# A change to a kernel

A Trainium2 kernel in raw Bass. Each change is traced through the code before it is run; then its result is given, and at the end why.

## The inputs

From the reference program:

~~~python
D_MODEL = 1024
BATCH = 1
SEQ = 256
DEPTH = 2
N_MIXERS = 2
N_LAYERS_A = (DEPTH + 1) // 2
N_LAYERS_B = DEPTH // 2
A_HEADS = 4
A_QK_DIM = D_MODEL // (2 * A_HEADS)
A_V_DIM = D_MODEL // A_HEADS
A_CHUNK = 128
A_HQ = A_HEADS * A_QK_DIM
A_HV = A_HEADS * A_V_DIM
A_IN_COLS = 2 * A_HQ + 2 * A_HV + 2 * A_HEADS
B_HEADS = 8
B_HEAD_DIM = D_MODEL // (2 * B_HEADS)
B_V_DIM = 2 * B_HEAD_DIM
B_ROT_DIM = B_HEAD_DIM // 4
ROPE_THETA = 500000.0
Q_BLOCK = 128
B_IN_COLS = 3 * D_MODEL
N_EXPERTS = 16
N_GROUPS = 4
EXPERTS_PER_GROUP = N_EXPERTS // N_GROUPS
TOP_K = 2
D_EXPERT = 512
MOE_BLOCK = 128
EPS = 1e-6
RW_HEADS = 8
RW_HEAD = 64
RW_DIM = RW_HEADS * RW_HEAD
RW_LORA_W = 64
RW_LORA_A = 64
RW_LORA_G = 128
RW_SPLITS = [RW_DIM, 2 * RW_DIM, 3 * RW_DIM, 3 * RW_DIM + RW_LORA_W,
             3 * RW_DIM + RW_LORA_W + RW_LORA_A]
SG_GROUPS = 4
SG_CHUNK = 128
SG_GROUP_DIM = 128
SG_DIM = SG_GROUPS * SG_GROUP_DIM
AB_IN_DIM = AB_SHIFT_DIM + 2 * SG_DIM
MLA_HEADS = 16
def setup_inputs(seed=0):
    out = dict(first_inputs(seed))
    for name, value in second_inputs(seed + 1).items():
        if name != "x":
            out[name + "_2"] = value
    return out
def setup_inputs(seed=0):
    import zlib
    import numpy as np
    out = dict(_drawn_inputs(seed))
    spreads = {}
    factors = {'a_h_norm': 3.146,
     'b_q_norm': 5.425,
     'b_k_norm': 7.773,
     'b_lam_k1': 2.699,
     'b_lam_k2': 3.351,
     'b_o_norm': 3.678,
     'rw_w2_2': 8.0,
     'rw_a0_2': 2.877,
     'rw_k_k_2': 8.0,
     'rw_k_a_2': 4.887,
     'rw_gn_g_2': 8.0,
     'rw_gn_b_2': 7.707,
     'sg_ln_g_2': 8.0,
     'sg_ln_b_2': 8.0,
     'sg_b_2': 2.749,
     'mla_q_norm_2': 8.0,
     'mla_kv_norm_2': 8.0,
     'moe_b_group_2': 8.0,
     'moe_b_expert_2': 8.0}
    for name, (base, spread) in spreads.items():
        noise = np.random.default_rng([zlib.crc32(name.encode()), seed]).standard_normal(out[name].shape)
        drawn = base * np.exp(spread * noise) if base else spread * noise
        out[name] = jnp.asarray(drawn.astype(out[name].dtype))
    for name, factor in factors.items():
        out[name] = (out[name] * factor).astype(out[name].dtype)
    return out
~~~

## The kernel

This version passes the check below. Parts that the changes do not touch are left out, as marked.

~~~python
from contextlib import ExitStack, contextmanager
import math
import numpy as np
import concourse.bass as bass
from concourse import mybir
F32 = mybir.dt.float32
I32 = mybir.dt.int32
ALU = mybir.AluOpType
ACT = mybir.ActivationFunctionType
AX_X = mybir.AxisListType.X
P = 128
D = 1024
KT = D // P
S = 256
# ... lines 15 to 24 left out
ALPHA = 4 ** 0.25
# ... lines 26 to 108 left out
def stage(nc, tag, names):
    names = names.split()
    with ExitStack() as held:
        sems = [held.enter_context(nc.semaphore(f"{tag}_{n}", num=STAGE_SEM0 + i)) for i, n in enumerate(names)]
        with nc.Block() as block:
            yield (block, *sems)
        nc.all_engine_barrier(sems_to_clear=range(STAGE_SEM0, STAGE_SEM0 + len(names)))
# ... lines 116 to 139 left out
        self.X = sb("X", [P, KT, S])
        self.H = sb("H", [P, KT, S])
        self.big = sb("scratch", [P, NBUF * BUF])
        self.B = [self.big[:, i * BUF:(i + 1) * BUF] for i in range(NBUF)]
        self.PS = ctx.enter_context(nc.psum_tensor("PS", [P, 8, BANK], F32))
        self.vec = sb("vec", [P, NVEC])
        self.mod = sb("mod", [P, 96])
# ... lines 147 to 162 left out
        at, _ = VCOL[name]
# ... lines 164 to 172 left out
        _, a, b = self.plan[u].shape
# ... lines 174 to 197 left out
def project(C, tag, tiles, units, evict, on="act", nb=4, loads=(), late={}, late_evict=None,
# ... lines 199 to 202 left out
    for i, (u, _, _, _) in enumerate(tiles):
        if u is not None:
            last_of[u] = i
    with stage(nc, tag, "chain summed evicted late_evicted aside reply landed") as (
            block, chain, summed, evicted, late_evicted, aside, reply, landed):
        @block.sync
        def _(sp):
            for dst, src in loads:
                sp.dma_start(dst, src).then_inc(landed, 16)
            C.refill(sp, u0, units)
            if loads:
                sp.wait_ge(landed, 16 * len(loads))
        def gone(eng, i):
            if i in late:
                eng.wait_ge(late_evicted, sum(j in late for j in range(i + 1)))
            else:
                eng.wait_ge(evicted, sum(j not in late for j in range(i + 1)))
        @block.tensor
        def _(pe):
            seen = -1
            for i, (u, pairs, M, N) in enumerate(tiles):
# ... lines 224 to 230 left out
                if late.get(i) is not None:
                    gone(pe, late[i]) if late[i] >= 0 else pe.wait_ge(aside, -late[i])
# ... lines 233 to 236 left out
        def evictions(eng):
            for i, (u, _, M, N) in enumerate(tiles):
# ... lines 239 to 245 left out
                evict(eng, i, C.PS[0:M, i % nb, 0:N]).then_inc(evicted, 1)
        if on == "act":
            @block.scalar
            def _(act):
                evictions(act)
        else:
            @block.vector
            def _(dve):
                evictions(dve)
        if late or vector:
            @block.vector
# ... lines 257 to 265 stand in the diff
                if vector_end:
                    vector_end(dve, link, evicted)
    C.used += units
def cm_tiles(C, u, x, cols=None, m=P, kt=KT, at=0):
# ... lines 270 to 273 left out
def tm_tiles(C, u, x, kt=KT, cols=slice(None)):
    w = C.unit(C.used + u)
# ... lines 276 to 282 stand in the diff
    x = src if center is None else v(center)
    gb = min(2, groups)
    banks = groups // gb
# ... lines 286 to 293 stand in the diff
            @block.sync
            def _(sp):
                for dst, s in loads:
                    sp.dma_start(dst, s).then_inc(landed, 16)
                sp.wait_ge(landed, 16 * len(loads))
# ... lines 299 to 304 stand in the diff
                for b in range(banks):
                    dve.wait_ge(mean_sum, b + 1)
                    for i in range(steps):
                        j = b * gb * per + i * step
                        g = j // per
                        m = means[:, g:g + 2, :] if per == 1 else means[:, g:g + 1, :].to_broadcast([P, step, S])
                        nc.vector.scalar_tensor_tensor(x[:, j:j + step, :], m, -1.0 / n, src[:, j:j + step, :],
                                                       ALU.mult, ALU.add).then_inc(centered, 1)
                dve.wait_ge(centered, banks * steps)
            for b in range(banks):
                dve.wait_ge(root, b + 1)
# ... lines 316 to 320 left out
                if affine is None:
                    post(link, b)
                    continue
                for k in range(per):
                    nc.vector.scalar_tensor_tensor(affine[0][:, k, :], x[:, k, :], affine[1][:, k:k + 1], out[:, 0, :],
                                                   ALU.mult, ALU.mult).then_inc(scaled, 1)
        @block.scalar
        def _(act):
            for b in range(banks):
                for i in range(steps):
# ... lines 331 to 336 stand in the diff
                o, total = out[:, b * gb:b * gb + gb, :], sums[:, b * gb:b * gb + gb, :]
                act.wait_ge(square_sum, b + 1)
                bias = {} if eps is None else dict(bias=C.small[:, eps:eps + 1])
                nc.scalar.activation(o, total, ACT.Sqrt if by_root else ACT.Ln, scale=1.0 / n, **bias).then_inc(
                    root if by_root else logged, 1)
            if not by_root:
                for b in range(banks):
                    o = out[:, b * gb:b * gb + gb, :]
                    act.wait_ge(logged, b + 1)
                    nc.scalar.activation(o, o, ACT.Exp, scale=-0.5).then_inc(root, 1)
            if affine is not None:
                dst, _, bias = affine
                for k in range(per):
                    act.wait_ge(scaled, k + 1)
                    nc.scalar.activation(dst[:, k, :], dst[:, k, :], ACT.Identity, bias=bias[:, k:k + 1])
        @block.tensor
        def _(pe):
            if center is not None:
# ... lines 355 to 360 stand in the diff
            for b in range(banks):
                for g in range(b * gb, b * gb + gb):
                    for j in range(per):
                        tile = g * per + j
                        if tile % step == 0:
                            pe.wait_ge(squared, tile // step + 1)
# ... lines 367 to 373 stand in the diff
    def setup(link):
# ... lines 375 to 384 stand in the diff
    with stage(nc, "ada_start", "silu cleared") as (block, silu, cleared):
        @block.scalar
        def _(act):
            nc.scalar.activation(C.small[:, 8:16], C.v("c", 0, 8), ACT.Silu).then_inc(silu, 1)
        @block.vector
        def _(dve):
            nc.vector.memset(C.ada_ones[:, :], 0.0).then_inc(cleared, 1)
            nc.vector.memset(C.ada_win[:, :, :], 0.0).then_inc(cleared, 1)
            dve.wait_ge(silu, 1)
            dve.wait_ge(cleared, 2)
            nc.vector.memset(C.ada_ones[:, 31:32], 1.0)
            nc.vector.tensor_copy(C.ada_win[:, :, 31:32], C.small[:, 8:16].unsqueeze(2))
def ada_unit(C, pe, at, u, last_u=11):
# ... lines 398 to 409 left out
        last = C.nc.vector.tensor_scalar(acc, w[:, k, :], c, None, ALU.mult) if k == 0 else \
# ... lines 411 to 414 left out
def ada_finish(C, tag, l, units=0, first=0, n=12):
# ... lines 416 to 421 left out
            def _(sp):
                C.refill(sp, u0, units)
        @block.scalar
        def _(act):
            act.wait_ge(summed, 1)
            nc.scalar.copy(rows, C.PS[:, ADA_BANK, :]).then_inc(taken, 1)
        @block.tensor
        def _(pe):
            for u in range(units):
                ada_unit(C, pe, u0 + u, first + u, first + units - 1)
            pe.sem_inc(summed, 1) if not units else nc.tensor.transpose(
                C.PS[:, 0, 0:P], C.ident[:, :], C.ident[:, :]).then_inc(summed, 1)
            pe.wait_ge(taken, 1)
            for j in range(4):
                last = nc.tensor.transpose(C.PS[:, 1, j * P:(j + 1) * P], rows[:, j * P:(j + 1) * P], C.ident[:, :])
            last.then_inc(turned, 1)
        @block.vector
        def _(dve):
            link = linker(dve, chain)
            dve.wait_ge(turned, 1)
            got = C.PS[:, 1, :].rearrange("p (j g u) -> p u j g", g=4, u=32)[:, first:first + n]
            m = C.mod[:, 48 * l + 4 * first:48 * l + 4 * (first + n)]
            link(nc.vector.tensor_reduce(m.rearrange("p (u j) -> p u j", j=4), got, AX_X, ALU.add))
            nc.vector.tensor_tensor(m, m, C.v("b_ada", 48 * l + 4 * first, 4 * n), ALU.add)
# ... lines 446 to 450 left out
def add_alpha(C, dst):
    def evict(dve, i, ps):
        return C.nc.vector.scalar_tensor_tensor(dst[:, i, :], C.X[:, i, :], ALPHA, ps, ALU.mult, ALU.add)
    return evict
def attention(C, tag, items, scale, causal, maps, scores, values, combine, buf, mask):
# ... lines 456 to 458 left out
    W = maps * 2 * P
    E = [buf[:, i * W:(i + 1) * W].rearrange("p (m k) -> p m k", m=maps) for i in range(4)]
    at = 4 * W
    PT = [buf[:, at + i * 2 * P:at + (i + 1) * 2 * P].rearrange("p (b q) -> p b q", b=2) for i in range(2)]
    at += 4 * P
# ... lines 464 to 470 stand in the diff
        def _(pe):
# ... lines 472 to 483 stand in the diff
                    j = i - 3
                    pe.wait_ge(probs, j + 1)
                    if j >= 2:
                        pe.wait_ge(probs_T, j - 1)
                    for b in range(nks[j]):
                        last = nc.tensor.transpose(C.PS[:, 2 + j % 2, b * P:(b + 1) * P],
                                                   E[j % 4][:, 0, b * P:(b + 1) * P], C.ident[:, :])
# ... lines 491 to 504 left out
        def _(dve):
            mark, need = marker(dve, chain)
            for i in range(n + 2):
# ... lines 508 to 514 left out
                if j >= 0:
                    e, s = E[j % 4], sm[j % 4]
                    w = nks[j] * P
                    dve.wait_ge(expd, j + 1)
                    inverse = mark(nc.vector.reciprocal(s, s))
                if i < n:
                    if causal:
                        need(masked)
                    if i >= 4:
                        dve.wait_ge(expd, i - 3)
# ... lines 525 to 531 left out
                if i < n:
                    need(top)
                    nc.vector.tensor_scalar(mx[i % 4], mx[i % 4], -scale, None, ALU.mult).then_inc(limit, 1)
                if j >= 0 and maps == 2:
                    need(second)
                    nc.vector.scalar_tensor_tensor(e[:, 0, 0:w], e[:, 0, 0:w], s[:, 0:1], e[:, 1, 0:w],
                                                   ALU.mult, ALU.subtract).then_inc(probs, 1)
        @block.scalar
        def _(act):
            warm(C, ACT.Exp)
            for i in range(n + 4):
                if i < n:
                    act.wait_ge(limit, i + 1)
# ... lines 545 to 551 stand in the diff
                if 3 <= i < n + 3:
                    j = i - 3
                    act.wait_ge(transposed, j + 1)
                    if j >= 2:
                        act.wait_ge(pv_done, j - 1)
                    nc.scalar.copy(PT[j % 2][:, 0:nks[j], :],
                                   C.PS[:, 2 + j % 2, 0:nks[j] * P].rearrange("p (b q) -> p b q", q=P)).then_inc(probs_T, 1)
                if i >= 4:
                    j = i - 4
                    h, qb = items[j]
                    act.wait_ge(pv_done, j + 1)
                    _, M, _ = values(h, 0)[0]
                    parts = len(values(h, 0))
                    nc.scalar.copy(dest(h, qb), C.PS[0:M, 4 + j % 2, 0:parts * P].rearrange(
                        "p (b q) -> p b q", b=parts)).then_inc(out, 1)
def tiles3(x, j0=0, n=KT):
    return x[:, j0 * S:(j0 + n) * S].rearrange("p (j t) -> p j t", t=S)
def mlstm_loads(C):
    t, misc = C.t, C.B[4]
    return [(misc[:, 0:64].rearrange("p (k n) -> p k n", n=8),
# ... lines 572 to 576 left out
def mlstm(C):
# ... lines 578 to 591 left out
    tiles = cm_tiles(C, at[0], C.H) + cm_tiles(C, at[1], C.H) + tm_tiles(C, at[2], C.H) + tm_tiles(C, at[3], C.H) \
        + cm_tiles(C, at[4], C.H) + cm_tiles(C, at[5], C.H) \
        + [(None, [(wg[:, k, 4 * g:4 * g + 4], C.H[:, k, :]) for k in range(KT)], 4, S) for g in range(2)]
    def evict(act, i, ps):
# ... lines 596 to 602 left out
        if i < 20:
            return nc.scalar.activation(O[:, i - 12, :], ps, ACT.Sigmoid)
# ... lines 605 to 611 stand in the diff
            link(ada_fold(C, dve, link, at, FOLD[n % 2]))
            dve.sem_inc(C.freed(at), 1)
            dve.sem_inc(aside, 1)
    def add_up(n):
        def f(pe, aside, reply):
            u = 4 + n
            pe.wait_ge(aside, n + 1)
            nc.tensor.matmul(C.PS[0:32, ADA_BANK, :], C.ada_ones[:, 31 - u:63 - u], FOLD[n % 2],
                             start=(n == 0), stop=(u == 11)).then_inc(reply, 1)
        return f
    project(C, "ml_in", tiles, len(ML_UNITS), evict, vector=fold,
# ... lines 623 to 625 left out
    with stage(nc, "ml_gate", "chain abs_z log1p u_ready u_T") as (block, chain, abs_z, log1p, u_ready, u_T):
# ... lines 627 to 644 left out
        def _(act):
            act.wait_ge(abs_z, 1)
            nc.scalar.activation(tmp, tmp, ACT.Exp, scale=-1.0).then_inc(log1p, 1)
            act.wait_ge(log1p, 1)
            nc.scalar.activation(tmp, tmp, ACT.Ln, bias=1.0).then_inc(log1p, 1)
            act.wait_ge(u_ready, 2)
            nc.scalar.activation(emt, emt, ACT.Exp)
        @block.sync
        def _(sp):
            C.refill(sp, a0, 2)
        @block.tensor
        def _(pe):
            for x in range(2):
                ada_unit(C, pe, a0 + x, x)
            pe.wait_ge(u_ready, 1)
            for tt in range(TT):
                last = nc.tensor.transpose(C.PS[:, 0, 4 * tt:4 * tt + 4], u[:, tt * P:(tt + 1) * P], C.ident[0:4, 0:4])
            last.then_inc(u_T, 1)
# ... lines 663 to 666 left out
    with stage(nc, "ml_mix", "chain bcast clamped expd scored weighted summed taken") as (
            block, chain, bcast, clamped, expd, scored, weighted, summed, taken):
        @block.sync
        def _(sp):
            C.refill(sp, a0 + 2, 10)
# ... lines 672 to 700 left out
        def _(dve):
# ... lines 702 to 709 left out
            for h in range(4):
                d, w = Dm[h % 2], Wm[h % 2]
                dve.wait_ge(expd, h + 1)
# ... lines 713 to 729 left out
        def _(act):
            for h in range(4):
                act.wait_ge(clamped, h + 1)
                nc.scalar.activation(Dm[h % 2], Dm[h % 2], ACT.Exp).then_inc(expd, 1)
# ... lines 734 to 745 left out
def diff_attention_loads(C):
    m = C.B[9]
    return [(m[:, 0:P], C.const("rot_b")), (m[:, P:2 * P], C.const("causal_add")), (m[:, 256:258], C.const("inv_b")),
            (m[:, 1536:1792].bitcast(I32), C.t["positions"].to_broadcast([P, S])), (m[:, 1792:2048], C.row("lam"))]
def diff_attention(C):
# ... lines 751 to 760 left out
    tiles = sum([cm_tiles(C, u, C.H) for u in range(4)], []) + tm_tiles(C, 4, C.H) + tm_tiles(C, 5, C.H)
# ... lines 762 to 767 left out
        return nc.scalar.copy(V[:, tt, a * 512:(a + 1) * 512], ps)
    c1 = 6.28125
# ... lines 770 to 776 stand in the diff
        link(nc.vector.tensor_scalar(k, k, 12582912.0, None, ALU.subtract))
        for c in (c1, c2, c3):
# ... lines 779 to 786 left out
        dve.sem_inc(aside, 1)
        dve.wait_ge(aside, 2)
        nc.vector.tensor_scalar(lam[:, 4:5], lam[:, 2:3], lam[:, 3:4], LAM_INIT, ALU.subtract, ALU.add)
        nc.vector.tensor_scalar(C.small[:, 24:25], C.v("b_o_norm"), 1.0 - LAM_INIT, None, ALU.mult)
    def sines(act, aside):
        act.wait_ge(aside, 1)
        nc.scalar.activation(sin, ang, ACT.Sin)
        nc.scalar.activation(cos, k, ACT.Sin)
        nc.scalar.activation(lam[:, 2:4], lam[:, 0:2], ACT.Exp).then_inc(aside, 1)
# ... lines 796 to 807 left out
def norm_rope(C, tag, parts, rot, cos, sin):
    nc = C.nc
    chunks = []
    for n, (X, gain) in enumerate(parts):
# ... lines 812 to 816 left out
    with stage(nc, tag, "chain squared square_sum logged root normed scaled turned roped") as (
            block, chain, squared, square_sum, logged, root, normed, scaled, turned, roped):
        @block.tensor
        def _(pe):
            for c in range(n + 4):
                if c < n:
                    pe.wait_ge(squared, c + 1)
                    if c >= 4:
                        pe.wait_ge(logged, c - 3)
                    nc.tensor.matmul(two(c % 4), C.ones64[:, :], chunks[c][2], start=True, stop=True).then_inc(square_sum, 1)
# ... lines 827 to 833 left out
        def _(act):
            for x, _, sq, _ in chunks:
                nc.scalar.activation(sq, x, ACT.Square).then_inc(squared, 1)
            for half in (range(0, n // 2), range(n // 2, n)):
                for c in half:
                    act.wait_ge(square_sum, c + 1)
                    nc.scalar.activation(chunks[c][3], two(c % 4), ACT.Ln, bias=C.small[:, EPS_COL:EPS_COL + 1],
                                         scale=1.0 / 64).then_inc(logged, 1)
                for c in half:
                    act.wait_ge(logged, c + 1)
                    nc.scalar.activation(chunks[c][3], chunks[c][3], ACT.Exp, scale=-0.5).then_inc(root, 1)
        @block.gpsimd
        def _(pool):
            for c, (x, _, _, r) in enumerate(chunks):
                pool.wait_ge(normed, c + 1)
                nc.gpsimd.tensor_tensor(r, x, wide(cos), ALU.mult).then_inc(scaled, 1)
        @block.vector
        def _(dve):
            link = linker(dve, chain)
            for c in range(n + 2):
                if c < n:
                    x, gain, _, r = chunks[c]
                    dve.wait_ge(root, c + 1)
                    nc.vector.scalar_tensor_tensor(x, x, gain, r, ALU.mult, ALU.mult).then_inc(normed, 1)
                if c >= 2:
# ... lines 859 to 861 left out
                    dve.wait_ge(scaled, c - 1)
                    nc.vector.tensor_tensor(x, r, tmp, ALU.add).then_inc(roped, 1)
def mla_loads(C):
    m = C.B[9]
    return [(m[:, 0:P], C.const("rot_m")), (m[:, P:2 * P], C.const("causal_add")), (m[:, 256:512], C.const("cos_m")),
            (m[:, 512:768], C.const("sin_m"))]
def mla(C):
# ... lines 869 to 919 left out
    T = tiles3(C.B[7])
# ... lines 921 to 942 left out
    T = tiles3(C.B[0])
    project(C, "mla_out", cm_tiles(C, 0, O) + cm_tiles(C, 1, O), 2, add_alpha(C, T), on="dve",
            loads=cross_attention_loads(C))
# ... lines 946 to 948 left out
def cross_attention(C, tag, src, gain, bias):
    nc = C.nc
    M = tiles3(C.B[5])
# ... lines 952 to 966 left out
    with ExitStack() as held:
        mean_sum, centered, squared, square_sum, logged, root, scaled, normed = (
            held.enter_context(nc.semaphore(f"{tag}_ln_{n}")) for n in (
                "mean_sum", "centered", "squared", "square_sum", "logged", "root", "scaled", "normed"))
        def pe_means(pe, aside, reply):
            for j in range(KT):
                last = nc.tensor.matmul(means, C.ones[:, :], src[:, j, :], start=(j == 0), stop=(j == KT - 1))
            last.then_inc(mean_sum, 1)
        def pe_squares(pe, aside, reply):
            for j in range(KT):
                if j % 2 == 0:
# ... lines 978 to 984 stand in the diff
                                               src[:, j:j + 2, :], ALU.mult, ALU.add).then_inc(centered, 1)
            dve.wait_ge(centered, KT // 2)
            dve.wait_ge(root, 1)
            for j in range(KT):
                nc.vector.scalar_tensor_tensor(C.X[:, j, :], cen[:, j, :], gain[:, j:j + 1], r,
                                               ALU.mult, ALU.mult).then_inc(scaled, 1)
        def act_squares(act, aside):
            for j in range(0, KT, 2):
                act.wait_ge(centered, j // 2 + 1)
                nc.scalar.activation(sq[:, j:j + 2, :], cen[:, j:j + 2, :], ACT.Square).then_inc(squared, 1)
        def act_root(act, aside):
            act.wait_ge(square_sum, 1)
            nc.scalar.activation(r, squares, ACT.Ln, bias=C.small[:, LN_EPS_COL:LN_EPS_COL + 1], scale=1.0 / D).then_inc(logged, 1)
            act.wait_ge(logged, 1)
            nc.scalar.activation(r, r, ACT.Exp, scale=-0.5).then_inc(root, 1)
        def act_bias(act, aside):
            for j in range(KT):
                act.wait_ge(scaled, j + 1)
                nc.scalar.activation(C.X[:, j, :], C.X[:, j, :], ACT.Identity, bias=bias[:, j:j + 1]).then_inc(normed, 1)
        def pe_wait(pe, aside, reply):
            pe.wait_ge(normed, KT)
# ... lines 1006 to 1012 left out
    T = tiles3(C.B[0])
# ... lines 1014 to 1017 left out
        self.E, self.cap = E, CAP
        self.htok = C.B[6].rearrange("p (t d) -> p t d", t=TT)
        self.yacc = tiles3(C.B[7])
# ... lines 1021 to 1057 left out
def route(C, tag, M, X, hier):
    nc = C.nc
    E, G = M.E, 4
    per = E // G
# ... lines 1062 to 1075 left out
    mx, s1, s2, s3 = (take(1).rearrange("p t n -> p (t n)") for _ in range(4))
# ... lines 1077 to 1080 left out
    with stage(nc, tag, "chain logits sig chosen ranks ex") as (block, chain, logits, sig, chosen, ranks, ex):
# ... lines 1082 to 1101 left out
        def _(act):
# ... lines 1103 to 1111 left out
            if hier:
                act.wait_ge(ex, 1)
                nc.scalar.activation(ghot_in[:, 0:10], ghot_in[:, 0:10], ACT.Exp).then_inc(sig, 1)
# ... lines 1115 to 1179 left out
def list_left(C, M, link):
    nc, E = C.nc, M.E
    n = 3 * E
    o1 = lambda i: C.B[1][0:1, i * 96:i * 96 + n]
    live, before, key, hit, one = (o1(i) for i in range(5))
# ... lines 1185 to 1202 left out
def build_pick(nc, M, e, done):
# ... lines 1204 to 1210 left out
    last.then_inc(done, 1)
def gather(C, M, w, done):
# ... lines 1213 to 1218 left out
        last = nc.tensor.transpose(C.PS[0:w, 3, tt * P:(tt + 1) * P], M.pick_w[:, tt, 0:w], C.ident[:, :])
    last.then_inc(done, 1)
def take_gathered(C, M, w, done):
# ... lines 1222 to 1224 left out
    nc.scalar.copy(M.gT_next[0:w, :], C.PS[0:w, 3, 0:S]).then_inc(done, 1)
def row_product(C, x, ws, bank, col=slice(None)):
# ... lines 1227 to 1236 left out
        last = nc.tensor.transpose(C.PS[:, bank, f * P:f * P + w], M.act[0:w, f * P:(f + 1) * P], C.ident[0:w, 0:w])
# ... lines 1238 to 1242 left out
        last = nc.tensor.matmul(C.PS[:, bank, j * S:(j + 1) * S], M.yg[0:w, d * P:(d + 1) * P], gT[0:w, :],
                                start=True, stop=True)
    return last
def accumulate(C, M, q, bank, done):
    nc = C.nc
    y = M.yacc[:, 2 * q:2 * q + 2, :].rearrange("p j t -> p (j t)")
    nc.vector.tensor_tensor(y, y, C.PS[:, bank, :], ALU.add).then_inc(done, 1)
def experts(C, tag, M, sources):
    nc = C.nc
    E, u0 = M.E, C.used
# ... lines 1253 to 1255 left out
    with stage(nc, tag, names) as (block, picked, gathered, taken, gate_done, up_done, silu_done, act_ready, act_turned,
                                   actT_ready, down_done, y_taken, scattered, added, gT_moved, chain):
        @block.sync
        def _(sp):
            with sp.Fori(0, pairs - 1) as i:
                for j in range(6):
                    v = u0 + RING + j
                    src = sources[j // 2](2 * i + (2 + j % 2))
                    sp.wait_ge(C.slot_free[v % RING], i + v // RING)
                    sp.dma_start(C.unit(v), src).then_inc(C.slot_loaded[v % RING], 16)
            C.refill(sp, u0 + 6 * (pairs - 1), 6)
# ... lines 1267 to 1320 left out
        def _(dve):
# ... lines 1322 to 1324 left out
            nc.vector.memset(M.yacc, 0.0).then_inc(added, 1)
# ... lines 1326 to 1341 left out
def experts_left(C, tag, M, sources):
    nc = C.nc
    names = "gate_in up_in down_in picked gathered taken gate_done silu_done act_ready act_turned actT_ready down_done y_taken scattered added"
    with stage(nc, tag, names) as (block, gate_in, up_in, down_in, picked, gathered, taken, gate_done, silu_done, act_ready, act_turned,
# ... lines 1346 to 1354 left out
        def _(sp):
            def body(n):
                e = entry(sp, 1, n, M.E - 1)
                srcs = [s(e) for s in sources]
                sp.wait_ge(down_done, n + 1)
                for dst, src, loaded in zip(M.ow, srcs, (gate_in, up_in, down_in)):
                    sp.dma_start(dst, src).then_inc(loaded, 16)
            blocks(sp, body)
# ... lines 1363 to 1386 left out
        def _(act):
            def body(n):
                act.wait_ge(gathered, n + 1)
                take_gathered(C, M, 64, taken)
                act.wait_ge(gate_done, n + 1)
                nc.scalar.activation(M.sil[0:64, :], C.PS[0:64, 2, :], ACT.Silu).then_inc(silu_done, 1)
                act.wait_ge(act_turned, n + 1)
                nc.scalar.copy(M.actT[:, :, 0:64],
                               C.PS[:, 4, :].rearrange("p (f c) -> p f c", c=P)[:, :, 0:64]).then_inc(actT_ready, 1)
                act.wait_ge(down_done, n + 2)
                nc.scalar.copy(M.yg[0:64, :], C.PS[0:64, 5:7, :].rearrange("p b n -> p (b n)")).then_inc(y_taken, 1)
            blocks(act, body)
        @block.vector
        def _(dve):
            dve.sem_inc(added, 1)
            def body(n):
                e, first = entry(dve, 1, n, M.E - 1), entry(dve, 9, n, S - 64)
# ... lines 1404 to 1413 left out
                y = M.yacc.rearrange("p j t -> p (j t)")
                nc.vector.tensor_tensor(y, y, C.PS[:, 0:4, :].rearrange("p b n -> p (b n)"), ALU.add).then_inc(added, 1)
            blocks(dve, body)
def moe1(C, tag, l):
    t = C.t
    M = Moe(C, 16)
    route(C, tag + "r", M, C.H, False)
    gu = t["moe_w_gu"][l].rearrange("e (k p) n -> e p k n", p=P)
    dn = t["moe_w_down"][l].rearrange("e (k p) n -> e p k n", p=P)
# ... lines 1423 to 1435 stand in the diff
    route(C, tag + "r", M, C.X, True)
    v = lambda w: w[l].rearrange("e (k p) n -> e p k n", p=P)
    g, u, d = v(t["moe_w_gate_2"]), v(t["moe_w_up_2"]), v(t["moe_w_down_2"])
    src = (lambda e: g[e], lambda e: u[e], lambda e: d[e])
# ... lines 1440 to 1451 stand in the diff
    Hf = C.H[:, :, :].rearrange("p j t -> p (j t)")
    return [(W[:, 0:512].rearrange("p (g t) -> p g t", g=4), t["sg_ws_T"]), (W[:, 512:1024], C.row("sg_ln_g_2")),
            (W[:, 1024:1536], C.row("sg_ln_b_2")), (W[:, 1536:2048], C.row("sg_b_2")),
            (C.B[4][:, 1024:1152], C.const("key_le")),
# ... lines 1456 to 1462 stand in the diff
    PR = C.big[:, 0:14 * S].rearrange("p (j t) -> p j t", t=S)
    U = half(B[2], 0)
# ... lines 1465 to 1478 left out
    first_mix = len(tiles)
# ... lines 1480 to 1490 left out
    def shift(dve, link, j0, n, df):
        pr = PR[:, j0:j0 + n, :]
        nc.vector.tensor_tensor(df[:, :, 1:S], pr[:, :, 0:S - 1], pr[:, :, 1:S], ALU.subtract)
        link(nc.vector.tensor_scalar(df[:, :, 0:1], pr[:, :, 0:1], -1.0, None, ALU.mult))
        for j in range(n):
# ... lines 1496 to 1502 stand in the diff
        link(nc.vector.tensor_scalar(mean, mean, 1.0 / P, None, ALU.mult))
        link(nc.vector.tensor_tensor(z, z, full(mean), ALU.subtract))
        link(nc.vector.tensor_tensor(q3, z, z, ALU.mult))
        link(nc.vector.tensor_reduce(var, q3, AX_X, ALU.add))
        nc.vector.tensor_scalar(var, var, 1.0 / P, LN_EPS, ALU.mult, ALU.add).then_inc(aside, 1)
        dve.wait_ge(aside, 2)
        link(nc.vector.reciprocal(var, var))
        link(nc.vector.tensor_tensor(z, z, full(var), ALU.mult))
        both = lambda x: x.unsqueeze(1).to_broadcast([P, TT, 512])
        link(nc.vector.tensor_tensor(Z, Z, both(lng), ALU.mult))
# ... lines 1513 to 1518 stand in the diff
    def low_rank(act, aside):
        act.wait_ge(aside, 4)
        nc.scalar.activation(PR[0:64, 12, :], PR[0:64, 12, :], ACT.Tanh)
        nc.scalar.activation(PR[:, 13, :], PR[:, 13, :], ACT.Sigmoid)
    def mixed(link, i, ps):
        g, tt = divmod(i - first_mix, 2)
        c = slice(tt * P, (tt + 1) * P)
        link(nc.vector.tensor_tensor(q3[:, i - first_mix, :], ps, bs[:, g, :], ALU.add))
        return nc.vector.tensor_tensor(MIX[:, 4 + g, c], q3[:, i - first_mix, :], U[:, g, c], ALU.mult)
    def shifts(dve, link, evicted):
        for n in range(3):
# ... lines 1530 to 1536 stand in the diff
    LW, CS = half(B[4], 0), half(B[4], 1)
    tiles = [(None, [(w2[0:64, j * P:(j + 1) * P], PR[0:64, 12, :])], P, S) for j in range(4)] \
        + [(None, [(w2[64:128, j * P:(j + 1) * P], PR[64:128, 12, :])], P, S) for j in range(4)] \
        + [(None, [(g2[:, j * P:(j + 1) * P], PR[:, 13, :])], P, S) for j in range(4)]
    def evict(act, i, ps):
        if i < 4:
            return nc.scalar.activation(LW[:, i, :], ps, ACT.Sigmoid, bias=C.v("rw_w0_2", i))
        if i < 8:
            return nc.scalar.activation(A[:, i - 4, :], ps, ACT.Sigmoid, bias=C.v("rw_a0_2", i - 4))
        return nc.scalar.copy(G[:, i - 8, :], ps)
    KK, BV = half(B[5], 0), half(B[5], 1)
    K2, E = half(B[6], 0), half(B[6], 1)
    At, Bt, Kt, Rt = half(B[7], 0), half(B[7], 1), half(B[8], 0), half(B[8], 1)
    RN = half(B[8], 1)
# ... lines 1551 to 1557 stand in the diff
        link(nc.vector.memset(flat(E).rearrange("p (n c) -> p n c", c=RC)[:, :, 0:1], 0.0))
        dve.wait_ge(evicted, 4)
        link(nc.vector.tensor_scalar(LW, LW, -math.exp(-0.5), None, ALU.mult))
        link(nc.vector.tensor_tensor_scan(flat(CS), flat(E), flat(LW), 0.0, ALU.mult, ALU.add))
        nc.vector.tensor_tensor(LW, CS, LW, ALU.subtract)
        dve.wait_ge(evicted, 8)
# ... lines 1564 to 1575 left out
    with stage(nc, "rw_scale", "chain expd used bonus") as (block, chain, expd, used, bonus):
        @block.tensor
        def _(pe):
            for j in range(4):
                last = nc.tensor.matmul(C.PS[:, j // 2, (j % 2) * S:(j % 2 + 1) * S], C.ones64[:, :], E[:, j, :],
                                        start=True, stop=True)
            last.then_inc(bonus, 1)
        @block.scalar
        def _(act):
            nc.scalar.activation(At, LW, ACT.Exp).then_inc(expd, 1)
            nc.scalar.activation(Rt, CS, ACT.Exp).then_inc(expd, 1)
            nc.scalar.activation(Bt, CS, ACT.Exp, scale=-1.0).then_inc(expd, 1)
        @block.vector
        def _(dve):
            link = linker(dve, chain)
            dve.wait_ge(bonus, 1)
            link(nc.vector.tensor_tensor(BON, C.PS[:, 0:2, :].rearrange("p b (h t) -> p (b h) t", t=S), v, ALU.mult))
            dve.wait_ge(expd, 3)
            link(nc.vector.tensor_copy(PC, flat(Rt).rearrange("p (j c u) -> p j c u", j=4, u=RC)[:, :, :, RC - 1]))
            link(nc.vector.tensor_tensor(Kt, K2, Bt, ALU.mult))
            link(nc.vector.tensor_tensor(Bt, BV, Bt, ALU.mult))
            link(nc.vector.tensor_tensor(Rt, r, Rt, ALU.mult))
            link(nc.vector.scalar_tensor_tensor(At, At, -1.0, KK, ALU.mult, ALU.mult))
# ... lines 1599 to 1603 left out
        def _(pe):
            for n, (src, _) in enumerate(srcs):
                for tt in range(TT):
                    for j in range(4):
                        last = nc.tensor.transpose(C.PS[:, 2 * n + tt, j * P:(j + 1) * P], src[:, j, tt * P:(tt + 1) * P],
                                                   C.ident[:, :])
                last.then_inc(turned, 1)
        @block.scalar
        def _(act):
            for n, (_, dst) in enumerate(srcs):
                act.wait_ge(turned, n + 1)
                nc.scalar.copy(dst, C.PS[:, 2 * n:2 * n + 2, :])
# ... lines 1616 to 1629 left out
    for tb in range(TT):
# ... lines 1631 to 1676 left out
            def _(act):
                act.wait_ge(turned, 1)
                for hh in range(2):
                    nc.scalar.copy(X0[:, 4 * hh:4 * hh + 4, 0:64],
                                   C.PS[:, 2, :].rearrange("p (j c) -> p j c", c=P)[:, :, 64 * hh:64 * hh + 64])
                act.wait_ge(turned, 2)
                nc.scalar.copy(X0[:, :, 64:128], C.PS[:, 4, :].rearrange("p (i c) -> p i c", c=64))
        with stage(nc, f"rw_inv{tb}", "chain squared grown taken applied solved gturned") as (
                block, chain, squared, grown, taken, applied, solved, gturned):
            @block.tensor
            def _(pe):
                for n in range(3):
# ... lines 1689 to 1694 left out
                    last.then_inc(squared, 1)
# ... lines 1696 to 1711 left out
            def _(act):
                for n in range(3):
                    act.wait_ge(squared, n + 1)
# ... lines 1715 to 1803 left out
    def setup(link):
# ... lines 1805 to 1815 left out
    T = tiles3(B[0])
    project(C, "ab_out", cm_tiles(C, 0, MIX) + cm_tiles(C, 1, MIX), 2, add_alpha(C, T), on="dve",
            loads=cross_attention_loads(C))
# ... lines 1819 to 1846 left out
def two_blocks(nc, t, cnames, out):
    with ExitStack() as ctx:
        C = Chip(nc, t, ctx, cnames)
        C.plan = weight_plan(t)
        with stage(nc, "start", "landed") as (block, landed):
            @block.sync
            def _(sp):
                small = [(C.vec[:, :], t["vec"]), (C.ident[:, :], C.const("ident")), (C.ones[:, :], C.const("ones")),
                         (C.ones64[:, :], C.const("ones64")), (C.X[:, :, :], t["x_T"])] + mlstm_loads(C)
                for dst, src in small:
                    sp.dma_start(dst, src).then_inc(landed, 16)
                for v in range(RING):
                    C.load(sp, v)
                sp.wait_ge(landed, 16 * len(small))
            @block.vector
            def _(dve):
                for col, value in ((EPS_COL, EPS), (LN_EPS_COL, LN_EPS), (GN_EPS_COL, GN_EPS), (ONE_COL, 1.0)):
# ... lines 1864 to 1881 stand in the diff
            def _(sp):
                sp.dma_start(out, C.X[:, :, :]).then_inc(stored, 16)
                sp.wait_ge(stored, 16)
def column(a):
    return np.ascontiguousarray(np.asarray(a, np.float32).reshape(-1, P).T)
# ... lines 1887 to 1892 left out
        elif n in ("b_q_norm", "b_k_norm"):
# ... lines 1894 to 1936 left out
~~~

## The check

Each version is built for the chip and then run in the instruction-level simulator with its race detector on. The run must end, and the outputs must be finite and agree with the reference within bounds. A version can fail by a data race, a semaphore race, a deadlock, NaN or inf, wrong values, a read of memory that it has not written, or a refusal by the build. The simulator fills memory that was never written with NaN and refuses most reads of bytes that still belong to an earlier tile.

## Change 1, to the kernel above

~~~diff
--- before.py
+++ after.py
@@ -257,9 +257,7 @@
             def _(dve):
                 link = linker(dve, chain)
                 if vector:
-                    if loads:
-                        dve.wait_ge(landed, 16 * len(loads))
-                    vector(dve, link, evicted, aside, reply)
+                    vector(dve, link, evicted, aside, reply, landed)
                 for i in sorted(late):
                     dve.wait_ge(summed, i + 1)
                     late_evict(link, i, C.PS[0:tiles[i][2], i % nb, 0:tiles[i][3]]).then_inc(late_evicted, 1)
@@ -276,7 +274,7 @@
     return [(u, [(x[:, k, tt * P:(tt + 1) * P], w[:, k, cols]) for k in range(kt)], P, w[:, 0, cols].free_size())
             for tt in range(TT)]
 def norm(C, tag, src, groups, per, mat, n, eps, sq, out, post=None, affine=None, center=None, floor=None,
-         setup=None, loads=()):
+         setup=None, loads=(), before=None):
     nc = C.nc
     v = lambda x: x if len(x.shape) == 3 else x.rearrange("p (j t) -> p j t", t=S)
     src, sq = v(src), v(sq)
@@ -286,8 +284,8 @@
     by_root = floor is not None
     step = 2
     steps = per * gb // step
-    with stage(nc, tag, "chain mean_sum centered squared square_sum logged root scaled landed") as (
-            block, chain, mean_sum, centered, squared, square_sum, logged, root, scaled, landed):
+    with stage(nc, tag, "chain made mean_sum centered squared square_sum logged root scaled landed") as (
+            block, chain, made, mean_sum, centered, squared, square_sum, logged, root, scaled, landed):
         view = lambda b0: C.PS[:, b0:b0 + banks, :].rearrange("p b (h t) -> p (b h) t", t=S)
         sums, means = view(0), view(4)
         if loads:
@@ -299,6 +297,10 @@
         @block.vector
         def _(dve):
             link = linker(dve, chain)
+            if before is not None:
+                for j in range(groups * per):
+                    before(j).then_inc(made, 1)
+                dve.wait_ge(made, groups * per)
             if setup is not None:
                 setup(link)
             if center is not None:
@@ -331,6 +333,8 @@
                     j = b * gb * per + i * step
                     if center is not None:
                         act.wait_ge(centered, b * steps + i + 1)
+                    elif before is not None:
+                        act.wait_ge(made, j + step)
                     nc.scalar.activation(sq[:, j:j + step, :], x[:, j:j + step, :], ACT.Square).then_inc(squared, 1)
             warm(C, ACT.Sqrt if by_root else ACT.Ln)
             for b in range(banks):
@@ -355,6 +359,8 @@
                 for b in range(banks):
                     for g in range(b * gb, b * gb + gb):
                         for j in range(per):
+                            if before is not None:
+                                pe.wait_ge(made, g * per + j + 1)
                             last = nc.tensor.matmul(means[:, g, :], mat, src[:, g * per + j, :],
                                                     start=(j == 0), stop=(j == per - 1))
                     last.then_inc(mean_sum, 1)
@@ -367,7 +373,7 @@
                         last = nc.tensor.matmul(sums[:, g, :], mat, sq[:, tile, :],
                                                 start=(j == 0), stop=(j == per - 1))
                 last.then_inc(square_sum, 1)
-def modulated_norm(C, tag, gain, shift, scale, loads=()):
+def modulated_norm(C, tag, gain, shift, scale, loads=(), before=None):
     nc = C.nc
     a = C.small[:, 0:KT]
     r = C.B[1][:, 0:S]
@@ -375,10 +381,10 @@
         link(nc.vector.tensor_scalar(a, scale, 1.0, None, ALU.add))
         link(nc.vector.tensor_tensor(a, a, gain, ALU.mult))
     norm(C, tag, C.X[:, :, :], 1, KT, C.ones[:, :], D, EPS_COL, C.B[0], r.unsqueeze(1),
-         affine=(C.H[:, :, :], a, shift), setup=setup, loads=loads)
-def layer_norm(C, tag, src, g, b, loads=()):
+         affine=(C.H[:, :, :], a, shift), setup=setup, loads=loads, before=before)
+def layer_norm(C, tag, src, g, b, loads=(), before=None):
     norm(C, tag, src, 1, KT, C.ones[:, :], D, LN_EPS_COL, C.B[1], C.B[3][:, 0:S].unsqueeze(1),
-         affine=(C.X[:, :, :], g, b), center=C.B[2], loads=loads)
+         affine=(C.X[:, :, :], g, b), center=C.B[2], loads=loads, before=before)
 ADA_BANK = 7
 def ada_start(C):
     nc = C.nc
@@ -464,7 +470,9 @@
     mx = [buf[:, at + 2 * i:at + 2 * i + maps] for i in range(4)]
     sm = [buf[:, at + 8 + 2 * i:at + 8 + 2 * i + maps] for i in range(4)]
     nks = [(qb + 1 if causal else TT) for _, qb in items]
-    bank = lambda i, w0, w1: C.PS[:, 6 * (i % 2):6 * (i % 2) + maps, w0:w1]
+    first = ((0, 1, 6, 7), (0, 6))[maps - 1]
+    ahead = len(first)
+    bank = lambda i, w0, w1: C.PS[:, first[i % ahead]:first[i % ahead] + maps, w0:w1]
     with stage(nc, tag, "chain scored limit expd probs transposed probs_T pv_done out") as (
             block, chain, scored, limit, expd, probs, transposed, probs_T, pv_done, out):
         @block.tensor
@@ -472,12 +480,12 @@
             for i in range(n + 4):
                 if i < n:
                     h, qb = items[i]
-                    if i >= 2:
-                        pe.wait_ge(expd, i - 1)
+                    if i >= ahead:
+                        pe.wait_ge(expd, i - ahead + 1)
                     for m in range(maps):
                         pairs = scores(h, m, qb, nks[i])
                         for k, (lhsT, rhs) in enumerate(pairs):
-                            last = nc.tensor.matmul(C.PS[:, 6 * (i % 2) + m, 0:nks[i] * P], lhsT, rhs,
+                            last = nc.tensor.matmul(C.PS[:, first[i % ahead] + m, 0:nks[i] * P], lhsT, rhs,
                                                     start=(k == 0), stop=(k == len(pairs) - 1))
                     last.then_inc(scored, 1)
                 if 3 <= i < n + 3:
@@ -545,7 +553,7 @@
                     if i >= 4:
                         act.wait_ge(transposed, i - 3)
                     for m in range(maps):
-                        last = nc.scalar.activation(E[i % 4][:, m, 0:nks[i] * P], C.PS[:, 6 * (i % 2) + m, 0:nks[i] * P],
+                        last = nc.scalar.activation(E[i % 4][:, m, 0:nks[i] * P], C.PS[:, first[i % ahead] + m, 0:nks[i] * P],
                                                     ACT.Exp, bias=mx[i % 4][:, m:m + 1], scale=scale,
                                                     accum_out=sm[i % 4][:, m:m + 1])
                     last.then_inc(expd, 1)
@@ -605,7 +613,7 @@
         return nc.scalar.activation((gi, gf)[i - 20], ps, ACT.Identity, bias=C.v("b_if", i - 20)[0:4, :])
     fold_at = [C.used + i for i, x in enumerate(ML_UNITS) if x == "a"]
     FOLD = [C.B[7][:, i * 512:(i + 1) * 512] for i in range(2)]
-    def fold(dve, link, evicted, aside, reply):
+    def fold(dve, link, evicted, aside, reply, landed):
         for n, at in enumerate(fold_at):
             if n >= 2:
                 dve.wait_ge(reply, n - 1)
@@ -770,7 +778,7 @@
     c2 = float(np.float32(np.round((2 * math.pi - c1) * 2 ** 21) / 2 ** 21))
     c3 = float(np.float32(2 * math.pi - c1 - c2))
     half = float(np.nextafter(np.float32(math.pi), np.float32(0)))
-    def tables(dve, link, evicted, aside, reply):
+    def tables(dve, link, evicted, aside, reply, landed):
         link(nc.vector.tensor_copy(ang, posi))
         link(nc.vector.tensor_scalar(ang, ang, inv, None, ALU.mult))
         link(nc.vector.tensor_scalar(k, ang, 1 / (2 * math.pi), 12582912.0, ALU.mult, ALU.add))
@@ -978,7 +986,7 @@
                     pe.wait_ge(squared, j // 2 + 1)
                 last = nc.tensor.matmul(squares, C.ones[:, :], sq[:, j, :], start=(j == 0), stop=(j == KT - 1))
             last.then_inc(square_sum, 1)
-        def dve_norm(dve, link, evicted, aside, reply):
+        def dve_norm(dve, link, evicted, aside, reply, landed):
             dve.wait_ge(mean_sum, 1)
             for j in range(0, KT, 2):
                 nc.vector.scalar_tensor_tensor(cen[:, j:j + 2, :], means.unsqueeze(1).to_broadcast([P, 2, S]), -1.0 / D,
@@ -1423,13 +1431,10 @@
     src = (lambda e: gu[e, :, :, 0:512], lambda e: gu[e, :, :, 512:1024], lambda e: dn[e])
     experts(C, tag + "e", M, src)
     experts_left(C, tag + "o", M, src)
-    nc = C.nc
-    with stage(nc, tag + "x", "done") as (block, done):
-        @block.vector
-        def _(dve):
-            for k in range(KT):
-                nc.vector.scalar_tensor_tensor(C.X[:, k, :], M.yacc[:, k, :], C.mod[:, 48 * l + 40 + k:48 * l + 41 + k], C.X[:, k, :],
-                                               ALU.mult, ALU.add)
+    def close(k):
+        return C.nc.vector.scalar_tensor_tensor(C.X[:, k, :], M.yacc[:, k, :], C.mod[:, 48 * l + 40 + k:48 * l + 41 + k],
+                                                C.X[:, k, :], ALU.mult, ALU.add)
+    return close
 def moe2(C, tag, l):
     t = C.t
     M = Moe(C, 32)
@@ -1440,12 +1445,9 @@
     experts(C, tag + "e", M, src)
     experts_left(C, tag + "o", M, src)
     T = M.yacc
-    nc = C.nc
-    with stage(nc, tag + "x", "done") as (block, done):
-        @block.vector
-        def _(dve):
-            nc.vector.scalar_tensor_tensor(T, C.X[:, :, :], ALPHA, T, ALU.mult, ALU.add)
-    return T
+    def close(k):
+        return C.nc.vector.scalar_tensor_tensor(T[:, k, :], C.X[:, k, :], ALPHA, T[:, k, :], ALU.mult, ALU.add)
+    return T, close
 def mixer_ab_loads(C):
     t = C.t
     W, w2, g2 = C.B[3], C.B[7][:, 0:512], C.B[7][:, 512:1024]
@@ -1456,7 +1458,7 @@
             (w2[0:64, :], t["rw_w2_2"]), (w2[64:128, :], t["rw_a2_2"]), (g2, t["rw_g2_2"])] \
         + [(Hf[:, 1024 + i * P:1024 + (i + 1) * P], C.const(n))
            for i, n in enumerate(("rw_d", "rw_dT", "rw_oT", "rw_ltT", "rw_leT"))]
-def mixer_ab(C):
+def mixer_ab(C, close):
     nc, t = C.nc, C.t
     B = C.B
     half = lambda b, i: tiles3(b, 4 * i, 4)
@@ -1496,7 +1498,10 @@
             last = nc.vector.scalar_tensor_tensor(pr[:, j, :], df[:, j, :], C.v("ab_mu_2", j0 + j), pr[:, j, :],
                                                   ALU.mult, ALU.add)
         return last
-    def gate_norm(dve, link, evicted, aside, reply):
+    def gate_norm(dve, link, evicted, aside, reply, landed):
+        for k in range(KT):
+            close(k).then_inc(reply, 1)
+        dve.wait_ge(landed, 16 * len(mixer_ab_loads(C)))
         dve.wait_ge(evicted, 6)
         nc.vector.tensor_tensor(ws, ws, le.unsqueeze(1).to_broadcast([P, 4, P]), ALU.mult)
         link(nc.vector.tensor_reduce(mean, z, AX_X, ALU.add))
@@ -1513,6 +1518,8 @@
         nc.vector.tensor_tensor(Z, Z, both(lnb), ALU.add).then_inc(aside, 1)
         dve.wait_ge(evicted, 8)
         shift(dve, link, 12, 2, DF[0]).then_inc(aside, 1)
+    def whole(pe, aside, reply):
+        pe.wait_ge(reply, KT)
     def gate_root(act, aside):
         act.wait_ge(aside, 1)
         nc.scalar.activation(var, var, ACT.Sqrt).then_inc(aside, 1)
@@ -1530,7 +1537,7 @@
             dve.wait_ge(evicted, 12 + 4 * n)
             shift(dve, link, 4 * n, 4, DF[1 + n])
     project(C, "ab_in", tiles, 6, evict, loads=mixer_ab_loads(C), late=late, late_evict=mixed, vector=gate_norm,
-            vector_end=shifts, scalar_at={9: gate_root, first_mix + 8: low_rank})
+            vector_end=shifts, scalar_at={9: gate_root, first_mix + 8: low_rank}, tensor_at={0: whole})
     w2, g2 = B[7][:, 0:512], B[7][:, 512:1024]
     r, k, v = PR[:, 0:4, :], PR[:, 4:8, :], PR[:, 8:12, :]
     A, G = half(B[3], 0), half(B[3], 1)
@@ -1551,7 +1558,7 @@
     BON = A
     flat = lambda x: x.rearrange("p j t -> p (j t)")
     PC = C.small[:, 32:64].rearrange("p (j c) -> p j c", j=4)
-    def decays(dve, link, evicted, aside, reply):
+    def decays(dve, link, evicted, aside, reply, landed):
         for j in range(4):
             nc.vector.tensor_scalar(KK[:, j, :], k[:, j, :], C.v("rw_k_k_2", j), None, ALU.mult)
         link(nc.vector.memset(E, 1.0))
@@ -1864,18 +1871,21 @@
                     nc.vector.memset(C.small[:, col:col + 1], value)
         ada_start(C)
         ada_finish(C, "ada0", 0, 4, n=4)
+        close = None
         for l in range(2):
             mod = C.mod[:, 48 * l:48 * l + 48]
             modulated_norm(C, f"n1_{l}", C.v("norm1", 8 * l, 8), mod[:, 0:8], mod[:, 8:16],
-                           diff_attention_loads(C) if l else ())
+                           diff_attention_loads(C) if l else (), close)
             (mlstm, diff_attention)[l](C)
             modulated_norm(C, f"n2_{l}", C.v("norm2", 8 * l, 8), mod[:, 24:32], mod[:, 32:40], moe1_loads(C))
-            moe1(C, f"moe1_{l}", l)
+            close = moe1(C, f"moe1_{l}", l)
         for l in range(2):
             gb = lambda n: (C.v(f"ln{n}_g_2", 8 * l, 8), C.v(f"ln{n}_b_2", 8 * l, 8))
-            T = cross_attention(C, f"xa{l}", (mixer_ab, mla)[l](C), *gb(1))
+            T = mla(C) if l else mixer_ab(C, close)
+            T = cross_attention(C, f"xa{l}", T, *gb(1))
             layer_norm(C, f"ln2_{l}", T, *gb(2), moe2_loads(C, l))
-            layer_norm(C, f"ln3_{l}", moe2(C, f"moe2_{l}", l), *gb(3), mla_loads(C) if l == 0 else ())
+            T, last = moe2(C, f"moe2_{l}", l)
+            layer_norm(C, f"ln3_{l}", T, *gb(3), () if l else mla_loads(C), last)
         assert C.used == len(C.plan)
         with stage(nc, "end", "stored") as (block, stored):
             @block.sync
~~~

### Trace

1. Hunks in order.
- `project`: the vector branch no longer waits on `landed`; it passes `landed` to the callback.
- `norm`: new `before` argument and new semaphore `made`; DVE runs `before(j)` for each tile, ACT waits on `made` before Square, PE waits on `made` before the mean matmuls.
- `modulated_norm`, `layer_norm`: pass `before` through.
- `attention`: score banks become `first = ((0, 1, 6, 7), (0, 6))[maps - 1]`, and the reuse wait becomes `expd >= i - ahead + 1`.
- `fold`, `tables`, `dve_norm`, `decays`: take `landed`.
- `moe1`, `moe2`: the closing stages are removed; `close(k)` is returned.
- `mixer_ab`: takes `close`, runs it in `gate_norm` with increments on `reply`; `whole` at `tensor_at` 0 waits for `reply >= 8`.
- `two_blocks`: hands the closures on.

2. `norm` with `before`, called as n1_1. Here groups = 1, per = 8, gb = 1, banks = 1, steps = 4. DVE issues `before(0)` to `before(7)`, `made` goes 1 to 8, then DVE waits for 8. ACT at i = 0 has j = 0 and waits `made >= 2`, then reads X tiles 0 and 1. At i = 2 it has j = 4 and waits for 6. At i = 3 it has j = 6 and waits for 8. Each Square reads only tiles already counted. One engine increments `made`, and the DVE queue is strict FIFO, so a count cannot be met by a later tile. The scaling reads of X on DVE come after its own wait for 8.

3. Buffers of that norm. `close` reads `M.yacc`, which is `tiles3(C.B[7])`, and writes X. Squares go to B[0] and the root to B[1]. Could the loads of n1_1 touch yacc while it is read? `diff_attention_loads` writes `m = C.B[9]` only. B[7] and B[9] are separate slices of `big`. That place is clean.

4. ln3 with `before`. `close(k)` writes T tile k in B[7] from X and T. PE waits `made >= g * per + j + 1`, so j = 0 waits for 1, j = 4 for 5, j = 7 for 8, each before its matmul reads `src`. DVE centres into B[2] only after `made >= 8`, and ACT Square follows `centered`. The affine product writes C.X, whose old values `close` reads; same engine, and the wait for 8 stands between. `mla_loads` goes to B[9]. Squares use B[1], the root B[3]. No overlap with B[7].

5. Semaphore room: `norm` now holds 10 names. `experts` already holds 16 in one stage from the same base, so 10 fits.

6. Attention, maps = 1. Items 0, 1, 2, 3 use banks 0, 1, 6, 7; item 4 returns to bank 0. PE at i = 4 waits `expd >= 1`, meaning item 0's Exp is done; that Exp had waited for `limit`, which follows the maximum on DVE. At i = 5 it waits for 2, for bank 1. Transposes use banks 2 and 3, and the products 4 and 5. With maps = 2, ahead = 2, items use banks 0-1 and 6-7 and the wait is `expd >= i - 1`, exactly the old one.

7. Could running further ahead overwrite E, mx or sm? PE writes none of them. ACT waits `transposed >= i - 3` before E[i % 4], which also implies `probs` for item i - 4, after sm was read. DVE waits `expd >= i - 3` before reusing mx. Those lines are unchanged. Bank 7 is ADA_BANK, but the maps = 2 form already occupied it, and the printed `ada_unit` calls sit in earlier parts. The product loop on PE is left out and is not judged.

8. The dropped `landed` wait in `project`. `tables` reads data loaded in n1_1, whose sync engine waits for all loads before the stage barrier. `gate_norm` now waits by itself, `landed >= 16 * len(mixer_ab_loads(C))`, the full count. The `loads` of the calls around `fold` and `decays` are partly left out; nothing is concluded there.

9. `mixer_ab`, the other consumer of a `moe1` closure. In the second pass of the first loop `close = moe1(C, f"moe1_{l}", l)` is left pending and goes to `mixer_ab(C, close)`. Inside stage ab_in, DVE starts with `close(0)` to `close(7)`, reading `M.yacc[:, k, :]`, that is B[7] columns 256k to 256k + 255: k = 0 reads 0:256, k = 1 reads 256:512, k = 3 reads 768:1024, k = 7 reads 1792:2048.

10. What does the sync engine do in the same stage? `for dst, src in loads: sp.dma_start(dst, src).then_inc(landed, 16)` runs with no wait before it. The list is `mixer_ab_loads(C)`, where `W, w2, g2 = C.B[3], C.B[7][:, 0:512], C.B[7][:, 512:1024]`, with destinations `w2[0:64, :]`, `w2[64:128, :]` and `g2`. These DMAs write B[7] columns 0:1024 on all 128 partitions, the bytes that `close(0)` to `close(3)` read.

11. Does anything order the two? DVE's wait on `landed` comes after all the closes, so it orders later reads only. `reply` is awaited by PE in `whole`, not by SP. The barrier before ab_in precedes both sides. Before the change, the removed stage `tag + "x"` ended in `nc.all_engine_barrier` between the yacc reads and these loads; that order went with it. The Trainium skill's DMA page says DMA engines do not wait on semaphores and that any wait is made by the issuing sequencer before dispatch. SP has none here, so the write and the reads are unordered. If the weights land first, X receives weight values instead of expert sums.

12. The rest of ab_in. `whole` waits for 8 and would cover the projection reads of X if `tensor_at` 0 is honoured before tile 0; the lines that call it are left out. PR evictions land in columns 0:3584, clear of B[7]. DVE does not wait on PE before its eight increments, so no cycle forms.

13. Ranking. The race on B[7] between the `w2`/`g2` DMAs and `close(0..3)` exists on every schedule as an unordered pair, and the detector should report it in ab_in. Wrong values would only follow from it. The norm and attention changes before that point hold, so a data race is the expected first failure.

Verdict before the run: it fails with a data race (chance of passing: 4 in 100).

### Result

The version failed with a data race.

~~~text
RaceCondition: Single-core race (core 0)
WRITE(scratch) without proper synchronization with prior op READ(scratch) which is DVE instruction #798, but this WRITE is only synchronized with DVE instructions through #797. The current op is SDMA packets on HWDGE queue of SP (qSPDynamicHW) engines 0,1,2,3,4,5,6,7,8,9,10,11,12,13,14,15 (#171 on engine 0).
Prior Instruction I-5213 : DVE TensorScalarPtr out=[dt.float32@X_set:[[2048, 128], [1, 256]]] in=[dt.float32@scratch_set+14336:[[20480, 128], [1, 256]], dt.float32@mod_set+88:[[96, 128], [1, 1]], dt.float32@X_set:[[2048, 128], [1, 256]]] op0=AluOpType.mult reverse0=False op1=AluOpType.add reverse1=False apply_transpose=False is_tensor_scalar_addr=False is_scalar_tensor_tensor=True is_tensor_tensor_scan=False negate_second_output=False  update:S[ab_in_reply]++1
Current Instruction I-4928 :  SP DMACopy out=[dt.float32@scratch_set+14336:[[20480, 64], [1, 512]]] in=[dt.float32@in_rw_w2_2_set:[[512, 64], [1, 512]]] queue=qSPDynamicHW mode=Copy oob_is_err=True cce_op=AluOpType.bypass single_packet=False ant_dge_precooked=False  update:S[ab_in_landed]+=16
~~~

## Trying a fix

Steps 9 to 11 found it. The READ is `close(0)`: scratch offset 14336 starts B[7], mod offset 88 is 48 + 40, and it increments `ab_in_reply`. The WRITE is SP's load of `w2[0:64, :]`, 512 columns at 14336. SP must await all eight `reply` increments before these loads.

~~~diff
--- before.py
+++ after.py
@@ -196,5 +196,5 @@
     assert at == n
     return out
-def project(C, tag, tiles, units, evict, on="act", nb=4, loads=(), late={}, late_evict=None,
+def project(C, tag, tiles, units, evict, on="act", nb=4, loads=(), late={}, late_evict=None, loads_after=0,
             vector=None, vector_end=None, scalar_at={}, tensor_at={}):
     nc = C.nc
@@ -208,4 +208,6 @@
         @block.sync
         def _(sp):
+            if loads_after:
+                sp.wait_ge(reply, loads_after)
             for dst, src in loads:
                 sp.dma_start(dst, src).then_inc(landed, 16)
@@ -1538,5 +1540,5 @@
             shift(dve, link, 4 * n, 4, DF[1 + n])
     project(C, "ab_in", tiles, 6, evict, loads=mixer_ab_loads(C), late=late, late_evict=mixed, vector=gate_norm,
-            vector_end=shifts, scalar_at={9: gate_root, first_mix + 8: low_rank}, tensor_at={0: whole})
+            vector_end=shifts, scalar_at={9: gate_root, first_mix + 8: low_rank}, tensor_at={0: whole}, loads_after=KT)
     w2, g2 = B[7][:, 0:512], B[7][:, 512:1024]
     r, k, v = PR[:, 0:4, :], PR[:, 4:8, :], PR[:, 8:12, :]
~~~

`close(0)` to `close(7)` wait for nothing inside ab_in and give `reply` exactly 8, so SP passes and every load follows the B[7] reads. DVE waits on `landed` only afterwards, hence no cycle. Other projections keep `loads_after=0`. The remaining risk lies in later stages the race hid, chiefly the four-bank attention and the `made` waits in ln3, and in left-out lines, such as the place where `tensor_at` calls `whole`. Chance of passing: 86 in 100.

The patched version passed the check.

The run confirms that holding SP behind the closes removes the race, and no second fault showed; the patched version was not run on a chip. The fault is cured with more order than needed. "SP must await all eight" is too strong: only `close(0)` to `close(3)` read the columns of `w2` and `g2`, so a count of 4 suffices. Loads into `C.B[3]`, `C.B[4]` and `C.H` lose their overlap with the closes.

## Why change 1 failed

The deciding rule is in the Trainium skill's DMA page: DMA engines do not wait on semaphores, and any wait is made on the issuing sequencer before dispatch. In the earlier passing kernel the sum was taken in stage `tag + "x"`, whose `all_engine_barrier` preceded these loads. A chip is exposed too: weights that land early would be added into X in place of expert sums. How often that happens is not run.

The trace in hindsight. The forecast was right, and by the true cause. Steps 10 and 11 decided it. The message confirms the conflict with the first close; the other three that step 10 names are not named by it.

Step 5 is false in "`experts` already holds 16 in one stage": its unpacking, from `picked` to `chain`, has 15 names. The 10 of `norm` still fit.

Steps 7, 8 and 12 leaned in part on left-out lines, and said so in part: not, for example, for the DVE and `probs` lines behind step 7 when maps = 1. The patched version keeps the four-bank score scheme, the `before` closures and the dropped `landed` wait in `project`, with the scalar loop of `attention` as the trace read it. Its pass settles those doubts for the simulator only. No second fault was named.

To carry over. When a stage with a closing barrier is folded into the next stage, compare every buffer the moved instructions read or write with the destinations of the DMAs that the next stage issues without waiting for those instructions, and every buffer they write with the sources of those DMAs. A wait on the DMA's completion after those reads does not order the DMA's write behind them.
